# A change to a kernel

A Trainium2 kernel in Tile. Each change is traced through the code before it is run; then its result is given, and at the end why.

## The inputs

From the reference program:

~~~python
D_MODEL = 1024
BATCH = 1
SEQ = 2048
DEPTH = 1
CONV_CH = D_MODEL // 4
CONV_GROUPS = 4
CONV_WIDTH = 31
RET_VDIM = 64
RET_KDIM = RET_VDIM // 2
RET_HEADS = (3 * D_MODEL // 8) // RET_VDIM
RET_CHUNK = 128
ATT_HDIM = 64
ATT_HEADS = (3 * D_MODEL // 8) // ATT_HDIM
DILATED_BRANCHES = ((128, 1), (512, 4), (2048, 16))
ATT_BLOCK = 128
N_BUCKETS = 32
MAX_DISTANCE = 2048
D_FF = 4 * D_MODEL
EPS = 1e-6
ROPE_BASE = 10000.0
NEG_INF = -1e30
RET_W = RET_HEADS * RET_VDIM
ATT_W = ATT_HEADS * ATT_HDIM
MIX_W = CONV_CH + RET_W + ATT_W
IN_SIZES = (2 * CONV_CH, RET_HEADS * RET_KDIM, RET_HEADS * RET_KDIM, RET_W, RET_W, ATT_W, ATT_W, ATT_W)
IN_W = sum(IN_SIZES)
IN_SPLITS = [sum(IN_SIZES[:i + 1]) for i in range(len(IN_SIZES) - 1)]
kernel_name = "hybrid_conv_retention_dilated_attn"
F32 = jnp.float32
_drawn_inputs = setup_inputs
def setup_inputs(seed: int = 0) -> dict:
    key = jax.random.key(seed)
    ks = jax.random.split(key, 15)
    nrm = lambda k, shape: jax.random.normal(k, shape, F32)
    return {
        "x": nrm(ks[0], (BATCH, SEQ, D_MODEL)),
        "norm1_g": 1.0 + 0.02 * nrm(ks[1], (DEPTH, D_MODEL)),
        "w_in": nrm(ks[2], (DEPTH, D_MODEL, IN_W)) * D_MODEL ** -0.5,
        "conv_w": nrm(ks[3], (DEPTH, CONV_WIDTH, CONV_CH)) * CONV_WIDTH ** -0.5,
        "conv_b": 0.02 * nrm(ks[4], (DEPTH, CONV_CH)),
        "conv_g": 1.0 + 0.02 * nrm(ks[5], (DEPTH, CONV_CH)),
        "ret_g": 1.0 + 0.02 * nrm(ks[6], (DEPTH, RET_W)),
        "q_g": 1.0 + 0.02 * nrm(ks[7], (DEPTH, ATT_HDIM)),
        "k_g": 1.0 + 0.02 * nrm(ks[8], (DEPTH, ATT_HDIM)),
        "w_out": nrm(ks[9], (DEPTH, MIX_W, D_MODEL)) * MIX_W ** -0.5,
        "norm2_g": 1.0 + 0.02 * nrm(ks[10], (DEPTH, D_MODEL)),
        "w_ff1": nrm(ks[11], (DEPTH, D_MODEL, D_FF)) * D_MODEL ** -0.5,
        "w_ff2": nrm(ks[12], (DEPTH, D_FF, D_MODEL)) * D_FF ** -0.5,
        "rel_bias": 0.1 * nrm(ks[13], (N_BUCKETS, ATT_HEADS)),
    }
def setup_inputs(seed=0):
    import zlib
    import numpy as np
    out = dict(_drawn_inputs(seed))
    spreads = {}
    factors = {'norm1_g': 3.174,
     'conv_b': 19.315,
     'conv_g': 60.84,
     'ret_g': 7.328,
     'q_g': 8.0,
     'k_g': 8.0,
     'norm2_g': 10.65,
     'rel_bias': 23.417}
    for name, (base, spread) in spreads.items():
        noise = np.random.default_rng([zlib.crc32(name.encode()), seed]).standard_normal(out[name].shape)
        drawn = base * np.exp(spread * noise) if base else spread * noise
        out[name] = __import__('jax').numpy.asarray(drawn.astype(out[name].dtype))
    for name, factor in factors.items():
        out[name] = (out[name] * factor).astype(out[name].dtype)
    return out
~~~

## The kernel

This version passes the check below. Parts that the changes do not touch are left out, as marked.

~~~python
import math
from contextlib import ExitStack
import numpy as np
import concourse.bass as bass
from concourse import mybir
from concourse._compat import with_exitstack
F32 = mybir.dt.float32
F32R = mybir.dt.float32r
I32 = mybir.dt.int32
AF = mybir.ActivationFunctionType
ALU = mybir.AluOpType
AX = mybir.AxisListType
PSUM = bass.MemoryType.PSUM
DRAM = bass.MemoryType.DRAM
P = 128
D = 1024
KT = D // P
S = 2048
NT = S // P
FF = 4096
NF = FF // P
CONV = 256
TAPS = 31
HEADS = 6
W3 = 384
EPS = 1e-6
DILS = (1, 4, 16)
BIG = 1e30
TW = 384
HALF = 1024
GRP = 2
LEAD = 2
GAP = 2
WB = 8
LATER = 1000
CONV_A = (1, 0, 1, 0, 1)
CH = 512
@with_exitstack
def kernel_body(ctx, tc, x, xT, w_in, g1, g2, conv_w, conv_b, conv_g, ret_g, qk_g,
                             w_out, w_ff1, w_ff2, rel_bias, ident_c, bands_c, rope_c, decay_c,
                             causal_c, groups_c, outT):
    nc = tc.nc
    const = ctx.enter_context(tc.tile_pool(name="const", bufs=1))
    small = ctx.enter_context(tc.tile_pool(name="small", bufs=4))
    dram = ctx.enter_context(tc.tile_pool(name="dram", bufs=1, space=DRAM))
    qkT_d = [[dram.tile([P, 2, CH], F32, name=f"qkT_d{p}_{c}") for c in range(4)] for p in range(3)]
    v_d = dram.tile([S, W3], F32, name="v_d")
    o_d = [[dram.tile([S, 132], F32, name=f"o_d{b}_{p}") for p in range(3)] for b in range(3)]
    mix_d = [[dram.tile([P, HALF], F32, name=f"mix_d{k}_{h}") for h in range(2)] for k in range(KT)]
    band_d = dram.tile([HEADS * 3, P * TW], F32, name="band_d")
    def load_const(src, shape, name):
        t = const.tile(shape, F32, name=name)
        nc.sync.dma_start(out=t[:], in_=src)
        return t
    ident = load_const(ident_c, [P, P], "ident")
    ones = const.tile([P, 1], F32, name="ones")
    nc.vector.memset(ones[:], 1.0)
    g1t = load_const(g1, [P, KT], "g1t")
    g2t = load_const(g2, [P, KT], "g2t")
    rstd = const.tile([P, NT], F32, name="rstd")
    rhalf = const.tile([P, NT], F32, name="rhalf")
    power = const.tile([P, 1], F32, name="power")
    nc.vector.memset(power[:], -0.5)
    def rsqrt(y, x, n):
        nc.gpsimd.tensor_tensor(out=y, in0=x, in1=power[:].to_broadcast([P, n]), op=ALU.pow)
    def bc(ap, shape, axis):
        return ap.unsqueeze(axis).to_broadcast(shape)
    psA = ctx.enter_context(tc.tile_pool(name="psA", bufs=2, space=PSUM))
    consA = ctx.enter_context(tc.tile_pool(name="consA", bufs=1))
    stage = ctx.enter_context(tc.tile_pool(name="stage", bufs=3))
    proj = ExitStack()
    cv1 = proj.enter_context(tc.tile_pool(name="cv1", bufs=1))
    wp = proj.enter_context(tc.tile_pool(name="wp", bufs=48))
    hp = proj.enter_context(tc.tile_pool(name="hp", bufs=6))
    xp = proj.enter_context(tc.tile_pool(name="xp", bufs=2))
    first = ExitStack()
    rp = first.enter_context(tc.tile_pool(name="rp", bufs=2, side="right"))
    glu = ExitStack()
    cvw = glu.enter_context(tc.tile_pool(name="cvw", bufs=16, side="right"))
    cvp = glu.enter_context(tc.tile_pool(name="cvp", bufs=2, side="right"))
    def load_a(src, shape, name, pool=consA):
        t = pool.tile(shape, F32, name=name)
        nc.sync.dma_start(out=t[:], in_=src)
        return t
    def split_weights(c0, n, pool, tag):
        hi, lo = [], []
        for k0 in range(0, KT, 2):
            raw = stage.tile([P, 2, 512], F32, tag="raw", name=f"wraw{c0}_{k0}")
            nc.sync.dma_start(out=raw[:, :, :n],
                              in_=w_in[k0 * P:(k0 + 2) * P, c0:c0 + n].rearrange("(u p) c -> p u c", p=P))
            for u in range(2):
                k = k0 + u
                a = pool.tile([P, n], F32R, tag=tag, name=f"whi{c0}_{k}")
                b = pool.tile([P, n], F32R, tag=tag, name=f"wlo{c0}_{k}")
                nc.scalar.activation(out=a[:], in_=raw[:, u, :n], func=AF.Copy, scale=g1t[:, k:k + 1])
                nc.vector.scalar_tensor_tensor(out=b[:], in0=raw[:, u, :n], scalar=g1t[:, k:k + 1],
                                               in1=a[:].bitcast(F32), op0=ALU.mult, op1=ALU.subtract)
                hi.append(a)
                lo.append(b)
        return hi, lo
    xsrc = xT.rearrange("(k p) t -> p k t", p=P)
    def load_x(i):
        xs = xp.tile([P, KT, P], F32, tag="xs", name="xs")
        nc.sync.dma_start(out=xs[:], in_=xsrc[:, :, P * i:P * (i + 1)])
        return xs
    def load_xn(i):
        xn = cvp.tile([P, D], F32, tag="xn", name="xn", bufs=1)
        nc.sync.dma_start(out=xn[:], in_=x[i * P:(i + 1) * P, :])
        return xn
    def split_x(xs):
        hh = hp.tile([P, KT, P], F32R, tag="h", name="hh")
        hl = hp.tile([P, KT, P], F32R, tag="h", name="hl")
        nc.scalar.activation(out=hh[:], in_=xs[:], func=AF.Copy)
        nc.vector.tensor_tensor(out=hl[:], in0=xs[:], in1=hh[:].bitcast(F32), op=ALU.subtract)
        return hh, hl
    def gemm(ps, hs, ws):
        hh, hl = hs
        wh, wl = ws
        for k in range(KT):
            for m, (a, b) in enumerate(((hh, wh), (hh, wl), (hl, wh))):
                nc.tensor.matmul(ps, a[:, k, :], b[k][:], start=(k == 0 and m == 0), stop=(k == KT - 1 and m == 2))
    def bias_bands():
        rb = cv1.tile([33, HEADS], F32, name="rb")
        nc.vector.memset(rb[:], 1.0)
        nc.sync.dma_start(out=rb[0:32, :], in_=rel_bias)
        for b in range(3):
            bands = rp.tile([33, TW], F32, tag="rqk", name="bands")
            nc.sync.dma_start(out=bands[:], in_=bands_c[:, b, :])
            for h in range(HEADS):
                pb = psA.tile([P, 512], F32, tag="pt", name="pb")
                nc.tensor.matmul(pb[:, :TW], rb[:, h:h + 1].to_broadcast([33, P]), bands[:],
                                 start=True, stop=True)
                bt = rp.tile([P, TW], F32, tag="rtmp", name="bt")
# ... lines 134 to 137 left out
    def prefetch(i):
        hq[i] = split_x(x_first.pop(0) if x_first else load_x(i))
    w_conv = split_weights(0, 2 * CONV, cvw, "cw")
    xn_first = [load_xn(0)]
    x_first.append(load_x(1))
    xn_first.append(load_xn(1))
    w_ret = [split_weights(512 + g * W3, W3, wp, "w") for g in range(3)]
    bias_bands()
    cwt = load_a(conv_w, [P, 2, TAPS], "cwt", cv1)
    cbt = load_a(conv_b, [P, 2], "cbt", cv1)
    cgh = load_a(conv_g, [P, 2], "cgh", cv1)
    nc.vector.tensor_scalar(out=cgh[:], in0=cgh[:], scalar1=0.5, scalar2=None, op0=ALU.mult)
    grp = load_a(groups_c[:, 0:2], [P, 2], "grp", cv1)
    cbufs = []
# ... lines 152 to 159 left out
    st8 = consA.tile([P, 2, 64], F32, name="st8")
    nc.vector.memset(st8[:], 0.0)
    def conv_chunk(c):
        cbuf = cbufs[c]
        accs = [cv1.tile([P, CH], F32, tag=f"acc{j}", name=f"acc{j}")[:] for j in range(2)]
        for w in range(TAPS):
            for j in range(2):
                src = cbuf[:, j, w:w + CH]
                if w == 0:
                    nc.vector.tensor_scalar(out=accs[j], in0=src, scalar1=cwt[:, j, 0:1],
                                            scalar2=cbt[:, j:j + 1], op0=ALU.mult, op1=ALU.add)
                else:
                    nc.vector.scalar_tensor_tensor(out=accs[j], in0=src, scalar=cwt[:, j, w:w + 1],
                                                   in1=accs[j], op0=ALU.mult, op1=ALU.add)
            if w % 3 == 2:
                yield
        for _ in range(2):
            yield
        pm = psA.tile([P, 512], F32, tag="o", name="pm")
        for j in range(2):
            sq = cv1.tile([P, CH], F32, tag="tc", name="sqc")[:]
            nc.scalar.activation(out=sq, in_=accs[j], func=AF.Square)
            for q in range(4):
                nc.tensor.matmul(pm[:, (j * 4 + q) * 2:(j * 4 + q) * 2 + 2], sq[:, q * P:(q + 1) * P],
                                 grp[:], start=True, stop=True)
        ms = small.tile([P, 16], F32, tag="msc", name="msc", bufs=2)
        nc.vector.tensor_scalar(out=ms[:], in0=pm[:, 0:16], scalar1=EPS, scalar2=None, op0=ALU.add)
        rc = small.tile([P, 16], F32, tag="rc", name="rc", bufs=2)
        rsqrt(rc[:], ms[:], 16)
        for _ in range(2):
            yield
        for j in range(2):
            pr = psA.tile([P, 512], F32, tag="pt", name="pr")
            for q in range(4):
                for g in range(2):
                    cc = (j * 4 + q) * 2 + g
                    nc.tensor.matmul(pr[g * 64:(g + 1) * 64, q * P:(q + 1) * P],
                                     rc[:, cc:cc + 1].to_broadcast([P, 64]), ident[:],
                                     start=True, stop=True)
            hn = accs[j]
            nc.vector.scalar_tensor_tensor(out=hn, in0=accs[j], scalar=cgh[:, j:j + 1], in1=pr[:],
                                           op0=ALU.mult, op1=ALU.mult)
            th = cv1.tile([P, CH], F32, tag="tc", name="thc")[:]
# ... lines 203 to 205 left out
            nc.sync.dma_start(out=mix_d[j][c // 2][:, (c % 2) * CH:(c % 2 + 1) * CH], in_=th)
        yield
    def conv_part(i):
        hs = hq[i]
        xn = xn_first[i] if i < 2 else load_xn(i)
        ms = small.tile([P, 1], F32, tag="ms1", name="ms")
        nc.scalar.activation(out=xn[:], in_=xn[:], func=AF.Square, accum_out=ms[:])
        nc.vector.tensor_scalar(out=ms[:], in0=ms[:], scalar1=1.0 / D, scalar2=EPS, op0=ALU.mult, op1=ALU.add)
        rsqrt(rstd[:, i:i + 1], ms[:], 1)
        nc.vector.tensor_scalar(out=rhalf[:, i:i + 1], in0=rstd[:, i:i + 1], scalar1=0.5, scalar2=None,
                                op0=ALU.mult)
        ps = psA.tile([P, 512], F32, tag="mm", name="ps")
        gemm(ps[:], hs, w_conv)
        aa = cvp.tile([P, CONV], F32, tag="aa", name="aa")
        nc.scalar.activation(out=aa[:], in_=ps[:, 0:CONV], func=AF.Copy, scale=rhalf[:, i:i + 1])
        th = cvp.tile([P, CONV], F32, tag="th", name="th")
        nc.scalar.activation(out=th[:], in_=ps[:, CONV:2 * CONV], func=AF.Tanh, scale=rhalf[:, i:i + 1])
        nc.vector.scalar_tensor_tensor(out=aa[:], in0=th[:], scalar=1.0, in1=aa[:],
                                       op0=ALU.add, op1=ALU.mult)
        yield
        pt = psA.tile([P, 512], F32, tag="pt", name="ptc")
        for j in range(2):
            nc.tensor.transpose(pt[:, j * P:(j + 1) * P], aa[:, j * P:(j + 1) * P], ident[:])
        if i % 4 == 0:
            cbuf = cv1.tile([P, 2, TAPS - 1 + CH], F32, tag="cbuf", name="cbuf", bufs=2)
            if i == 0:
                nc.vector.memset(cbuf[:, :, 0:TAPS - 1], 0.0)
            else:
                nc.gpsimd.tensor_copy(out=cbuf[:, :, 0:TAPS - 1], in_=cbufs[-1][:, :, CH:CH + TAPS - 1])
            cbufs.append(cbuf)
        t0 = TAPS - 1 + (i % 4) * P
        nc.scalar.activation(out=cbufs[-1][:, :, t0:t0 + P],
                             in_=pt[:, 0:2 * P].rearrange("p (j t) -> p j t", j=2), func=AF.Copy)
        if i % 4 == 3:
            conv_work.append(conv_chunk(i // 4))
        yield
    def retain(i):
        hs = hq[i]
        rs = rstd[:, i:i + 1]
        rt = rp.tile([P, 2, 2, 32], F32, tag="rt", name="rt")
        nc.sync.dma_start(out=rt[:], in_=rope_c[i * P:(i + 1) * P])
        ps = psA.tile([P, 512], F32, tag="mm", name="ps")
        gemm(ps[:, :W3], hs, w_ret[0])
        raw = rp.tile([P, W3], F32, tag="raw", name="rraw", bufs=1)
        nc.scalar.activation(out=raw[:], in_=ps[:, :W3], func=AF.Copy, scale=rs)
        qk = rp.tile([P, W3], F32, tag="rqk", name="rqk")
        tmp = rp.tile([P, W3], F32, tag="rtmp", name="rtmp")
# ... lines 253 to 262 left out
        ps = psA.tile([P, 512], F32, tag="mm", name="ps")
        gemm(ps[:, :W3], hs, w_ret[1])
        vv = rp.tile([P, W3], F32, tag="rv", name="rv")
# ... lines 266 to 269 left out
        ps = psA.tile([P, 512], F32, tag="mm", name="ps")
        gemm(ps[:, :W3], hs, w_ret[2])
        sg = rp.tile([P, W3], F32, tag="rg", name="rg")
        th = rp.tile([P, W3], F32, tag="rtmp", name="rth")
# ... lines 274 to 278 left out
        pt = psA.tile([P, 512], F32, tag="pt", name="ptr")
# ... lines 280 to 282 left out
        kT = rp.tile([P, 2, P], F32, tag="rkT", name="rkT", bufs=1)
        nc.scalar.activation(out=kT[:, 0, :], in_=pt[:, P:2 * P], func=AF.Copy)
        nc.scalar.activation(out=kT[0:64, 1, :], in_=pt[0:64, 3 * P:4 * P], func=AF.Copy)
        qm = rp.tile([P, HEADS, P], F32, tag="rqm", name="rqm", bufs=1)
# ... lines 287 to 290 left out
        if i > 0:
            qT = rp.tile([P, 2, P], F32, tag="rqT", name="rqT", bufs=1)
# ... lines 293 to 295 left out
        sm = rp.tile([P, HEADS, P], F32, tag="rsm", name="rsm", bufs=1)
        for a, (h0, h1, n) in enumerate(((0, 4, P), (4, 6, 64))):
            sp = psA.tile([P, 512], F32, tag="s", name="rsp")
# ... lines 299 to 302 left out
        if i > 0:
            sd = rp.tile([P, HEADS, 64], F32, tag="rtmp", name="rsd")
# ... lines 305 to 309 left out
        po = psA.tile([P, 512], F32, tag="o", name="rpo")
# ... lines 311 to 316 left out
        if i < NT - 1:
            pk = psA.tile([P, 512], F32, tag="o", name="rpk")
# ... lines 319 to 329 left out
        sq = rp.tile([P, W3], F32, tag="rtmp", name="rsq")
        nc.scalar.activation(out=sq[:], in_=po[:, :W3], func=AF.Square)
        ss = small.tile([P, HEADS], F32, tag="rss", name="rss")
        nc.vector.tensor_reduce(out=ss[:], in_=sq[:].rearrange("p (h d) -> p h d", h=HEADS), axis=AX.X, op=ALU.add)
        nc.vector.tensor_tensor(out=ss[:], in0=ss[:], in1=decay[:, 2], op=ALU.mult)
        nc.vector.tensor_scalar(out=ss[:], in0=ss[:], scalar1=EPS, scalar2=None, op0=ALU.add)
        rr = small.tile([P, HEADS], F32, tag="rrr", name="rrr")
        rsqrt(rr[:], ss[:], HEADS)
        nc.vector.tensor_tensor(out=rr[:], in0=rr[:], in1=decay[:, 1], op=ALU.mult)
        ro = rp.tile([P, W3], F32, tag="ro", name="ro", bufs=1)
        nc.vector.tensor_tensor(out=ro[:].rearrange("p (h d) -> p h d", h=HEADS),
                                in0=po[:, :W3].rearrange("p (h d) -> p h d", h=HEADS),
                                in1=bc(rr[:], [P, HEADS, 64], 2), op=ALU.mult)
        nc.gpsimd.tensor_tensor(out=ro[:], in0=ro[:], in1=sg[:], op=ALU.mult)
        yield
        pt = psA.tile([P, 512], F32, tag="pt", name="ptr2")
        for p in range(3):
            nc.tensor.transpose(pt[:, p * P:(p + 1) * P], ro[:, p * P:(p + 1) * P], ident[:])
        rm = rp.tile([P, 3, P], F32, tag="rm", name="rm", bufs=1)
        nc.scalar.activation(out=rm[:], in_=pt[:, :W3].rearrange("p (a t) -> p a t", a=3), func=AF.Copy)
        t0 = (i % 8) * P
        for p in range(3):
            nc.sync.dma_start(out=mix_d[2 + p][i // 8][:, t0:t0 + P], in_=rm[:, p, :])
        yield
    conv_work = []
    def some_conv(n):
        at = tc.cur_priority
        tc.cur_priority = at + LATER
        while n and conv_work:
            if next(conv_work[0], "end") == "end":
                conv_work.pop(0)
            else:
                n -= 1
        tc.cur_priority = at
    conv_of = [conv_part(i) for i in range(NT)]
    ret_of = [retain(i) for i in range(NT)]
    def go(g, taps=0):
        next(g, None)
        some_conv(taps)
    prefetch(0)
# ... lines 370 to 398 left out
    def att_weights(g):
        w_att.append(split_weights(1664 + g * W3, W3, wp, "w"))
    prefetch(NT - 1)
    go(c1)
# ... lines 403 to 423 left out
    qkp = second.enter_context(tc.tile_pool(name="qkp", bufs=2, reuse_waits="tile"))
    def att_part(i):
        hs = hq[i]
        qk = []
        ss = small.tile([P, 2 * HEADS], F32, tag="ssq", name="ssq")
        for s in range(2):
            ps = psA.tile([P, 512], F32, tag="mm", name="ps")
            gemm(ps[:, :W3], hs, w_att[s])
            raw = qkp.tile([P, W3], F32, tag="raw", name="raw", bufs=4)
            nc.scalar.activation(out=raw[:], in_=ps[:, :W3], func=AF.Copy, scale=rstd[:, i:i + 1])
            sq = qkp.tile([P, W3], F32, tag="sqq", name="sqq")
            nc.scalar.activation(out=sq[:], in_=raw[:], func=AF.Square)
            nc.vector.tensor_reduce(out=ss[:, s * HEADS:(s + 1) * HEADS],
                                    in_=sq[:].rearrange("p (h d) -> p h d", h=HEADS), axis=AX.X, op=ALU.add)
            qk.append(raw)
            yield
        ms = small.tile([P, 12], F32, tag="ms12", name="ms12")
        nc.vector.tensor_scalar(out=ms[:], in0=ss[:], scalar1=1.0 / 64, scalar2=EPS,
                                op0=ALU.mult, op1=ALU.add)
        rq = small.tile([P, 12], F32, tag="rq", name="rq")
# ... lines 444 to 450 left out
        ps = psA.tile([P, 512], F32, tag="mm", name="ps")
        gemm(ps[:, :W3], hs, w_att[2])
        vt = qkp.tile([P, W3], F32, tag="vt", name="vt")
        nc.scalar.activation(out=vt[:], in_=ps[:, :W3], func=AF.Copy, scale=rstd[:, i:i + 1])
        nc.sync.dma_start(out=v_d[i * P:(i + 1) * P, :], in_=vt[:])
        yield
        for s in range(2):
            pt = psA.tile([P, 512], F32, tag="pt", name="ptq")
            for p in range(3):
                nc.tensor.transpose(pt[:, p * P:(p + 1) * P], qk[s][:, p * P:(p + 1) * P], ident[:])
            tt = qkp.tile([P, 3, P], F32, tag="tt", name="tt")
            nc.scalar.activation(out=tt[:], in_=pt[:, :W3].rearrange("p (a t) -> p a t", a=3), func=AF.Copy)
            for p in range(3):
                nc.sync.dma_start(out=qkT_d[p][i // 4][:, s, (i % 4) * P:(i % 4 + 1) * P], in_=tt[:, p, :])
        yield
    att_of = [att_part(i) for i in range(NT)]
    prefetch(0)
# ... lines 468 to 481 left out
    skp = stk.enter_context(tc.tile_pool(name="skp", bufs=1, side="right", reuse_waits="tile"))
    qs = [skp.tile([P, S], F32R, name=f"qs{h}") for h in range(2)]
    khi = [skp.tile([P, S], F32R, name=f"khi{h}") for h in range(2)]
    klo = [skp.tile([P, S], F32R, name=f"klo{h}") for h in range(2)]
    tabp = stk.enter_context(tc.tile_pool(name="tabp", bufs=1, side="right", reuse_waits="tile"))
    def band_table(p, b, full):
        w = 2 * P if full else P
        t = tabp.tile([P, 2, w], F32, tag=f"tab{b}", name="tab")
        for h in range(2):
            src = band_d[(2 * p + h) * 3 + b][127:127 + P * (TW - 1)].rearrange("(q w) -> q w", w=TW - 1)
            nc.sync.dma_start(out=t[:, h, :], in_=src[:, 2 * P - w:2 * P])
        return t
    def load_tables(p):
        return [band_table(p, b, b < 2) for b in range(3)]
    def build(p, c):
        cs = slice(c * CH, (c + 1) * CH)
        for h in range(2):
            raw = stage.tile([P, 2, CH], F32, tag="raw", name="qkraw")
            for u in range(2):
                nc.sync.dma_start(out=raw[u * 64:(u + 1) * 64], in_=qkT_d[p][c][h * 64:(h + 1) * 64])
            nc.scalar.activation(out=qs[h][:, cs], in_=raw[:, 0, :], func=AF.Copy)
            nc.scalar.activation(out=khi[h][:, cs], in_=raw[:, 1, :], func=AF.Copy)
            nc.gpsimd.tensor_tensor(out=qs[h][64:P, cs], in0=raw[64:P, 0, :], in1=qs[h][64:P, cs].bitcast(F32),
                                    op=ALU.subtract)
            nc.gpsimd.tensor_tensor(out=klo[h][:, cs], in0=raw[:, 1, :], in1=khi[h][:, cs].bitcast(F32),
                                    op=ALU.subtract)
    go(att_of[0])
    for i in range(2, NT):
# ... lines 510 to 514 left out
        go(att_of[i])
        if i % 4 == 1 and i > 4:
            build(0, i // 4 - 1)
        if i == 8:
# ... lines 519 to 524 left out
    lp = att.enter_context(tc.tile_pool(name="lp", bufs=4, side="right", reuse_waits="tile"))
    op = att.enter_context(tc.tile_pool(name="op", bufs=3, side="right", reuse_waits="tile"))
    cp = att.enter_context(tc.tile_pool(name="cp", bufs=2, side="right", reuse_waits="tile"))
    vp = att.enter_context(tc.tile_pool(name="vp", bufs=4, side="right", reuse_waits="tile"))
    actp = ctx.enter_context(tc.tile_pool(name="actp", bufs=16, reuse_waits="tile"))
    wcp = ctx.enter_context(tc.tile_pool(name="wcp", bufs=WB, reuse_waits="tile"))
    def split(src, pool, tag, shape):
        a = pool.tile(shape, F32R, tag=tag, name="hi_" + tag)
        b = pool.tile(shape, F32R, tag=tag, name="lo_" + tag)
        raw = stage.tile(shape, F32, tag="raw", name="rawc")
        nc.sync.dma_start(out=raw[:], in_=src)
        nc.scalar.activation(out=a[:], in_=raw[:], func=AF.Copy)
        nc.vector.tensor_tensor(out=b[:], in0=raw[:], in1=a[:].bitcast(F32), op=ALU.subtract)
        return a, b
    def load_mix(k, H):
        return split(mix_d[k][H][:], actp, "act", [P, HALF])
    def load_wout(d):
        return split(w_out[d], wcp, "w", [P, KT, P])
    turn = [0]
    def attend(tab, blocks, odst):
        orow = op.tile([P, 2, 132], F32, tag="orow", name="orow")
        w = tab.shape[2]
        one = all(len(v) == 1 for _, _, v in blocks)
        step = P if one else 256
        turn[0] += 1
        if one:
            sps = [psA.tile([P, 512], F32, tag=("s", "mm")[turn[0] % 2], name="sp")] * 2
            pts = [psA.tile([P, 512], F32, tag="pt", name="pt")] * 2
        else:
            sps = [psA.tile([P, 512], F32, tag=("s", "mm")[h], name="sp") for h in range(2)]
            pts = [psA.tile([P, 512], F32, tag="pt", name="pt") for _ in blocks]
        for h in range(2):
            sp = sps[h]
            o = h * 256 if one else 0
            for u, (qsl, ksl, vlist) in enumerate(blocks):
                c0, n = o + u * step, len(vlist) * P
                nc.tensor.matmul(sp[:, c0:c0 + n], qs[h][:, qsl], khi[h][:, ksl], start=True, stop=False)
                nc.tensor.matmul(sp[:, c0:c0 + n], qs[h][:, qsl], klo[h][:, ksl], start=False, stop=True)
        for h in range(2):
            sp = sps[h]
            o = h * 256 if one else 0
            for u, (qsl, ksl, vlist) in enumerate(blocks):
                nk = len(vlist)
                c0, n = o + u * step, nk * P
                lt = lp.tile([P, 256], F32, tag="lt", name="lt", bufs=8)
                nc.vector.tensor_tensor_reduce(out=lt[:, :n], in0=sp[:, c0:c0 + n], in1=tab[:, h, w - n:w],
                                               scale=1.0, scalar=3.0e38, op0=ALU.add, op1=ALU.min,
                                               accum_out=orow[:, u, 128 + h:129 + h])
                nc.scalar.activation(out=lt[:, :n], in_=lt[:, :n], func=AF.Exp, scale=-1.0,
                                     bias=orow[:, u, 128 + h:129 + h], accum_out=orow[:, u, 130 + h:131 + h])
                for c in range(nk):
                    q = (u * 2 + h) if one else h * nk + c
                    nc.tensor.transpose(pts[u][:, q * P:(q + 1) * P], lt[:, c * P:(c + 1) * P], ident[:])
        po = psA.tile([P, 512], F32, tag="o", name="po")
        for u, (qsl, ksl, vlist) in enumerate(blocks):
            nk = len(vlist)
            if u == 0 or not one:
                st = lp.tile([P, 512], F32, tag="st", name="st")
                n = 512 if one else 2 * nk * P
                if turn[0] % 2 == 0 if one else u == 0:
                    nc.scalar.activation(out=st[:, :n], in_=pts[u][:, :n], func=AF.Copy)
                else:
                    nc.vector.tensor_copy(out=st[:, :n], in_=pts[u][:, :n])
            for h in range(2):
                for c in range(nk):
                    q = (u * 2 + h) if one else h * nk + c
                    nc.tensor.matmul(po[:, u * P + h * 64:u * P + (h + 1) * 64], st[:, q * P:(q + 1) * P],
                                     vlist[c][:, h * 64:(h + 1) * 64], start=(c == 0), stop=(c == nk - 1))
        pv = po[:, 0:2 * P].rearrange("p (u c) -> p u c", u=2)
        if one:
            nc.vector.tensor_copy(out=orow[:, :, 0:P], in_=pv)
        else:
            nc.scalar.activation(out=orow[:, :, 0:P], in_=pv, func=AF.Copy)
        nc.sync.dma_start(out=odst, in_=orow[:])
    def combine(p, g):
        ot = cp.tile([P, 4, 3, 132], F32, tag="ot", name="ot", bufs=1)
        for b in range(3):
            nc.sync.dma_start(out=ot[:, :, b, :],
                              in_=o_d[b][p][g * CH:(g + 1) * CH, :].rearrange("(n k) c -> k n c", k=P))
        yield
        nm = ot[:, :, :, 128:130]
        mn = small.tile([P, 4, 2], F32, tag="mn", name="mn")
        nc.vector.tensor_reduce(out=mn[:], in_=nm.rearrange("p n b h -> p n h b"), axis=AX.X, op=ALU.min)
        e = small.tile([P, 4, 3, 2], F32, tag="e", name="e")
        for b in range(3):
            nc.vector.tensor_tensor(out=e[:, :, b, :], in0=mn[:], in1=nm[:, :, b, :], op=ALU.subtract)
        nc.scalar.activation(out=e[:], in_=e[:], func=AF.Exp)
        se = small.tile([P, 4, 3, 2], F32, tag="se", name="se")
        for b in range(3):
            nc.vector.tensor_tensor(out=se[:, :, b, :], in0=e[:, :, b, :], in1=ot[:, :, b, 130:132], op=ALU.mult)
        den = small.tile([P, 4, 2], F32, tag="den", name="den")
        nc.vector.tensor_reduce(out=den[:], in_=se[:].rearrange("p n b h -> p n h b"), axis=AX.X, op=ALU.add)
        nc.vector.reciprocal(out=den[:], in_=den[:])
        for b in range(3):
            nc.vector.tensor_tensor(out=e[:, :, b, :], in0=e[:, :, b, :], in1=den[:], op=ALU.mult)
        for n in range(4):
            ov = ot[:, n, :, 0:P].rearrange("p b (h d) -> p b h d", h=2)
            nc.vector.tensor_tensor(out=ov, in0=ov, in1=bc(e[:, n], [P, 3, 2, 64], 3), op=ALU.mult)
        mt = cp.tile([P, 4, P], F32, tag="mt", name="mt", bufs=1)
        nc.gpsimd.tensor_tensor(out=mt[:], in0=ot[:, :, 0, 0:P], in1=ot[:, :, 1, 0:P], op=ALU.add)
        nc.gpsimd.tensor_tensor(out=mt[:], in0=mt[:], in1=ot[:, :, 2, 0:P], op=ALU.add)
        yield
        pt = psA.tile([P, 512], F32, tag="o", name="ptm")
        for n in range(4):
            nc.tensor.transpose(pt[:, n * P:(n + 1) * P], mt[:, n, :], ident[:])
        mo = cp.tile([P, 512], F32, tag="mo", name="mo", bufs=1)
        nc.scalar.activation(out=mo[:], in_=pt[:], func=AF.Copy)
        nc.sync.dma_start(out=mix_d[5 + p][g // 2][:, (g % 2) * 512:(g % 2 + 1) * 512], in_=mo[:])
    todo = []
    def tick():
        for x in todo:
            x[0] -= 1
        due = [x for x in todo if x[0] <= 0]
        todo[:] = [x for x in todo if x[0] > 0]
        for x in due:
            x[1]()
    def add_combine(delay, p, g):
        c = combine(p, g)
        for n in range(3):
            todo.append([delay + n * GAP, lambda: next(c, None)])
    def attention(p):
        pc = slice(p * P, (p + 1) * P)
        tab1, tab4, tab16 = load_tables(p) if p else tabs
        v16 = v_d[:, pc].rearrange("(k r) c -> k r c", r=16)
        o16 = o_d[2][p].rearrange("(k r) c -> k r c", r=16)
        v4 = v_d[:, pc].rearrange("(m k r) c -> r k m c", k=P, r=4)
        o4 = o_d[1][p].rearrange("(m k r) c -> r k m c", k=P, r=4)
        v1 = v_d[:, pc].rearrange("(n k) c -> k n c", k=P)
        o1 = o_d[0][p].rearrange("(n k) c -> k n c", k=P)
        v16t = [None]
        def branch16(r0):
            if r0 % 4 == 0:
                v16t[0] = vp.tile([P, 4, P], F32, tag="v", name="v16")
                nc.sync.dma_start(out=v16t[0][:], in_=v16[:, r0:r0 + 4, :])
            blocks = []
            for r in (r0, r0 + 1):
                sl = slice(r, r + 16 * P - 15, 16)
                blocks.append((sl, sl, [v16t[0][:, r % 4, :]]))
            attend(tab16, blocks, o16[:, r0:r0 + 2, :])
        def branch4(half, r):
            m0 = 2 * half
            lo0 = max(m0 - 1, 0)
            vt = vp.tile([P, 4, P], F32, tag="v", name="v4")
            nc.sync.dma_start(out=vt[:, :m0 + 2 - lo0, :], in_=v4[r][:, lo0:m0 + 2, :])
            blocks = []
            for m in (m0, m0 + 1):
                lo = max(m - 1, 0)
                q0 = 512 * m + r
                blocks.append((slice(q0, q0 + 4 * P - 3, 4), slice(512 * lo + r, q0 + 4 * P - 3, 4),
                               [vt[:, mm - lo0, :] for mm in range(lo, m + 1)]))
            attend(tab4, blocks, o4[r][:, m0:m0 + 2, :])
        def branch1(n):
            n0 = max(n - 1, 0)
            vt = vp.tile([P, 4, P], F32, tag="v", name="v1")
            nc.sync.dma_start(out=vt[:, :n + 2 - n0, :], in_=v1[:, n0:n + 2, :])
            blocks = []
            for nn in (n, n + 1):
                lo = max(nn - 1, 0)
                blocks.append((slice(nn * P, (nn + 1) * P), slice(lo * P, (nn + 1) * P),
                               [vt[:, m - n0, :] for m in range(lo, nn + 1)]))
            attend(tab1, blocks, o1[:, n:n + 2, :])
        if p:
            todo.append([1, lambda: build(p, 2)])
            todo.append([4, lambda: build(p, 3)])
        else:
            build(0, 3)
        for r in range(4):
            branch4(0, r)
            tick()
        for n in range(0, 8, 2):
            branch1(n)
            tick()
        for r0 in range(0, 16, 2):
            branch16(r0)
            tick()
        add_combine(2, p, 0)
        add_combine(4, p, 1)
        if p < 2:
            todo.append([3, lambda: build(p + 1, 0)])
        for r in range(4):
            branch4(1, r)
            tick()
        for n in range(8, 16, 2):
            branch1(n)
            if p < 2 and n == 10:
                build(p + 1, 1)
            if n == 10:
                add_combine(2, p, 2)
            tick()
        add_combine(2, p, 3)
    mix0, wout0 = [], []
    def ahead(k, d):
        at = tc.cur_priority
        tc.cur_priority = at + LATER
        if k is not None:
            mix0.append(load_mix(k, 0))
        if d is not None:
            wout0.append(load_wout(d))
        tc.cur_priority = at
    for p in range(3):
        if p == 2:
            for k in range(7):
                todo.append([8 + 2 * k, lambda k=k: ahead(k, None)])
            todo.append([21, lambda: ahead(None, 0)])
            todo.append([23, lambda: ahead(None, 1)])
            todo.append([25, lambda: ahead(7, 2)])
        attention(p)
    while todo:
        tick()
    att.close()
    stk.close()
    x1p = ctx.enter_context(tc.tile_pool(name="x1p", bufs=8, side="right", reuse_waits="tile"))
    tp = ctx.enter_context(tc.tile_pool(name="tp", bufs=2, side="right", reuse_waits="tile"))
    hidp = ctx.enter_context(tc.tile_pool(name="hidp", bufs=8, side="right", reuse_waits="tile"))
    wxp = ctx.enter_context(tc.tile_pool(name="wxp", bufs=2, side="right", reuse_waits="tile"))
    turn = [0]
    def bank(name):
        turn[0] += 1
        return psA.tile([P, CH], F32, tag=("mm", "s", "pt", "o")[turn[0] % 4], name=name)
    def mm3(ps, w, wsel, act, csel, first, last):
        for m, (a, b) in enumerate(((0, 0), (0, 1), (1, 0))):
            nc.tensor.matmul(ps, w[a][wsel], act[b][csel], start=(first and m == 0), stop=(last and m == 2))
    for H in range(2):
        mix = mix0 if H == 0 else [load_mix(k, H) for k in range(KT)]
        x1, h2 = [], []
        ssum = [tp.tile([P, CH], F32, tag="ssum", name=f"ssum{c}") for c in range(2)]
        for d in range(KT):
            wo = wout0[d] if H == 0 and d < len(wout0) else load_wout(d)
            xt = x1p.tile([P, HALF], F32, tag="x1", name=f"x1_{d}")
            nc.sync.dma_start(out=xt[:], in_=xT[d * P:(d + 1) * P, H * HALF:(H + 1) * HALF])
            for c in range(2):
                cs = slice(c * CH, (c + 1) * CH)
                ps = bank("psc")
                for k in range(KT):
                    mm3(ps[:], wo, (slice(None), k, slice(None)), mix[k], (slice(None), cs), k == 0, k == KT - 1)
                nc.vector.tensor_tensor(out=xt[:, cs], in0=xt[:, cs], in1=ps[:], op=ALU.add)
                if d == 0:
                    nc.scalar.activation(out=ssum[c][:], in_=xt[:, cs], func=AF.Square)
                else:
                    sq = tp.tile([P, CH], F32, tag="sq", name="sq2")
                    nc.scalar.activation(out=sq[:], in_=xt[:, cs], func=AF.Square)
                    nc.gpsimd.tensor_tensor(out=ssum[c][:], in0=ssum[c][:], in1=sq[:], op=ALU.add)
            x1.append(xt)
        for k in range(KT):
            hh = actp.tile([P, HALF], F32R, tag="act", name=f"h2h{k}")
            hl = actp.tile([P, HALF], F32R, tag="act", name=f"h2l{k}")
            nc.scalar.activation(out=hh[:], in_=x1[k][:], func=AF.Copy, scale=g2t[:, k:k + 1])
            nc.vector.scalar_tensor_tensor(out=hl[:], in0=x1[k][:], scalar=g2t[:, k:k + 1],
                                           in1=hh[:].bitcast(F32), op0=ALU.mult, op1=ALU.subtract)
            h2.append((hh, hl))
        rb = tp.tile([P, HALF], F32, tag="rb", name="rb", bufs=1)
        for c in range(2):
            pm = bank("pm2")
            for q in range(4):
                nc.tensor.matmul(pm[:, q:q + 1], ssum[c][:, q * P:(q + 1) * P], ones[:], start=True, stop=True)
            ms = small.tile([P, 4], F32, tag="ms4", name="ms4")
            nc.vector.tensor_scalar(out=ms[:], in0=pm[:, 0:4], scalar1=1.0 / D, scalar2=EPS,
                                    op0=ALU.mult, op1=ALU.add)
            r2 = small.tile([P, 4], F32, tag="r2", name="r2")
            rsqrt(r2[:], ms[:], 4)
            pr = bank("pr2")
            for q in range(4):
                nc.tensor.matmul(pr[:, q * P:(q + 1) * P], r2[:, q:q + 1].to_broadcast([P, P]), ident[:],
                                 start=True, stop=True)
            nc.scalar.activation(out=rb[:, c * CH:(c + 1) * CH], in_=pr[:], func=AF.Copy)
        def ff1(g):
            hid, w2 = [], []
            for f in range(g * GRP, (g + 1) * GRP):
                w1 = split(w_ff1[f], wxp if f % GRP == 0 else wcp, "w", [P, KT, P])
                hh = hidp.tile([P, HALF], F32R, tag="hid", name="hidh")
                hl = hidp.tile([P, HALF], F32R, tag="hid", name="hidl")
                for c in range(2):
                    cs = slice(c * CH, (c + 1) * CH)
                    ps = bank("psf")
                    for k in range(KT):
                        mm3(ps[:], w1, (slice(None), k, slice(None)), h2[k], (slice(None), cs), k == 0, k == KT - 1)
                    r = tp.tile([P, CH], F32, tag="r", name="r")
                    nc.vector.scalar_tensor_tensor(out=r[:], in0=ps[:], scalar=0.0, in1=rb[:, cs],
# ... lines 803 to 805 left out
                    nc.vector.tensor_tensor(out=hl[:, cs], in0=r[:], in1=hh[:, cs].bitcast(F32), op=ALU.subtract)
                hid.append((hh, hl))
                w2.append(split(w_ff2[f * P:(f + 1) * P, :], wcp, "w", [P, D]))
            return hid, w2
        def ff2(g, hid, w2):
            for d in range(KT):
                for c in range(2):
                    cs = slice(c * CH, (c + 1) * CH)
                    ps = bank("pso")
                    for u in range(GRP):
                        mm3(ps[:], w2[u], (slice(None), slice(d * P, (d + 1) * P)), hid[u], (slice(None), cs),
                            u == 0, u == GRP - 1)
                    nc.vector.tensor_tensor(out=x1[d][:, cs], in0=x1[d][:, cs], in1=ps[:], op=ALU.add)
                if g == NF // GRP - 1:
                    nc.sync.dma_start(out=outT[d * P:(d + 1) * P, H * HALF:(H + 1) * HALF], in_=x1[d][:])
        ahead = ff1(0)
        for g in range(NF // GRP):
            cur = ahead
            if g + 1 < NF // GRP:
                ahead = ff1(g + 1)
            ff2(g, *cur)
def _shape_constants():
    ident = np.eye(P, dtype=np.float32)
    bands = np.zeros((33, 3, TW), np.float32)
    c = np.arange(TW)
    dist = 255 - c
    valid = (dist >= 0) & (dist <= P)
    for b, dil in enumerate(DILS):
        n = np.clip(dist, 0, P) * dil
        nf = np.maximum(n, 1).astype(np.float32)
# ... lines 836 to 840 left out
    inv = (1.0 / (np.float32(10000.0) ** np.linspace(0, 1, 16, dtype=np.float32))).astype(np.float32)
    ang = (np.arange(S, dtype=np.float32)[:, None] * inv[None, :]).astype(np.float64)
    cos, sin = np.repeat(np.cos(ang), 2, axis=1), np.repeat(np.sin(ang), 2, axis=1)
    sin[:, 0::2] *= -1.0
    ks = 32.0 ** -0.5
    rope = np.stack([np.stack([cos, cos * ks], 1), np.stack([sin, sin * ks], 1)], 1).astype(np.float32)
    lg = np.log(1.0 - 2.0 ** (-5.0 - np.arange(HEADS)))
    j = np.arange(P)[:, None] + 1.0
    decay = np.zeros((P, 4, HEADS), np.float32)
    decay[:, 0] = np.exp(-lg * j)
# ... lines 851 to 860 left out
    groups[64:, 1] = 1.0 / 64
    return ident, bands, rope, decay, causal, groups
def _layout(x, norm1_g, w_in, conv_w, conv_b, conv_g, ret_g, q_g, k_g, w_out, norm2_g, w_ff1, w_ff2, rel_bias):
    a = {}
# ... lines 865 to 871 left out
    a["conv_g"] = conv_g[0].reshape(2, P).T
    a["ret_g"] = np.broadcast_to(ret_g[0][None], (P, W3))
    a["qk_g"] = np.broadcast_to(np.stack([q_g[0], k_g[0]])[:, None], (2, P, 64))
    a["w_out"] = w_out[0].reshape(KT, P, KT, P).transpose(2, 1, 0, 3)
    a["w_ff1"] = w_ff1[0].reshape(KT, P, NF, P).transpose(2, 1, 0, 3)
    a["w_ff2"] = w_ff2[0]
    a["rel_bias"] = rel_bias
    for name, v in zip(("ident_c", "bands_c", "rope_c", "decay_c", "causal_c", "groups_c"), _shape_constants()):
        a[name] = v
    return {k: np.ascontiguousarray(v) for k, v in a.items()}
def kernel(**inputs):
    import concourse.bacc as bacc
# ... lines 884 to 887 left out
    args = [nc.dram_tensor(n, v.shape, mybir.dt.from_np(v.dtype), kind="ExternalInput").ap()
            for n, v in arrays.items()]
    out = nc.dram_tensor("outT", (D, S), F32, kind="ExternalOutput").ap()
    with tile.TileContext(nc, schedule_with_timeline_sim=True) as tc:
        kernel_body(tc, *args, out)
    r = run_bass_kernel_spmd(nc, [arrays], core_ids=[0])
    return np.ascontiguousarray(r.results[0]["outT"].T)[None]
~~~

## The check

Each version is built for the chip and then run in the instruction-level simulator with its race detector on. The run must end, and the outputs must be finite and agree with the reference within bounds. A version can fail by a data race, a semaphore race, a deadlock, NaN or inf, wrong values, a read of memory that it has not written, or a refusal by the build. The simulator fills memory that was never written with NaN and refuses most reads of bytes that still belong to an earlier tile. Tile gives a tile its slot at its first write; tiles of one tag take their slots in the order in which the code first writes them, while other ready work may be reordered; a deadlock over slots is found when the kernel is built.

## Change 1, to the kernel above

~~~diff
--- before.py
+++ after.py
@@ -31,6 +31,7 @@
 GRP = 2
 LEAD = 2
 GAP = 2
+AHEAD = 2
 WB = 8
 LATER = 1000
 CONV_A = (1, 0, 1, 0, 1)
@@ -547,12 +548,12 @@
         one = all(len(v) == 1 for _, _, v in blocks)
         step = P if one else 256
         turn[0] += 1
+        par = turn[0] % 2
+        lts = {}
         if one:
-            sps = [psA.tile([P, 512], F32, tag=("s", "mm")[turn[0] % 2], name="sp")] * 2
-            pts = [psA.tile([P, 512], F32, tag="pt", name="pt")] * 2
+            sps = [psA.tile([P, 512], F32, tag=("s", "mm")[par], name="sp")] * 2
         else:
             sps = [psA.tile([P, 512], F32, tag=("s", "mm")[h], name="sp") for h in range(2)]
-            pts = [psA.tile([P, 512], F32, tag="pt", name="pt") for _ in blocks]
         for h in range(2):
             sp = sps[h]
             o = h * 256 if one else 0
@@ -572,23 +573,37 @@
                                                accum_out=orow[:, u, 128 + h:129 + h])
                 nc.scalar.activation(out=lt[:, :n], in_=lt[:, :n], func=AF.Exp, scale=-1.0,
                                      bias=orow[:, u, 128 + h:129 + h], accum_out=orow[:, u, 130 + h:131 + h])
+                lts[h, u] = lt
+        yield
+        if one:
+            pts = [psA.tile([P, 512], F32, tag="pt", name="pt")] * 2
+        else:
+            pts = [psA.tile([P, 512], F32, tag="pt", name="pt") for _ in blocks]
+        for u, (qsl, ksl, vlist) in enumerate(blocks):
+            nk = len(vlist)
+            for h in range(2):
                 for c in range(nk):
                     q = (u * 2 + h) if one else h * nk + c
-                    nc.tensor.transpose(pts[u][:, q * P:(q + 1) * P], lt[:, c * P:(c + 1) * P], ident[:])
-        po = psA.tile([P, 512], F32, tag="o", name="po")
+                    nc.tensor.transpose(pts[u][:, q * P:(q + 1) * P], lts[h, u][:, c * P:(c + 1) * P], ident[:])
+        sts = []
         for u, (qsl, ksl, vlist) in enumerate(blocks):
             nk = len(vlist)
             if u == 0 or not one:
                 st = lp.tile([P, 512], F32, tag="st", name="st")
                 n = 512 if one else 2 * nk * P
-                if turn[0] % 2 == 0 if one else u == 0:
+                if par if one else u == 0:
                     nc.scalar.activation(out=st[:, :n], in_=pts[u][:, :n], func=AF.Copy)
                 else:
                     nc.vector.tensor_copy(out=st[:, :n], in_=pts[u][:, :n])
+            sts.append(st)
+        yield
+        po = psA.tile([P, 512], F32, tag="o", name="po")
+        for u, (qsl, ksl, vlist) in enumerate(blocks):
+            nk = len(vlist)
             for h in range(2):
                 for c in range(nk):
                     q = (u * 2 + h) if one else h * nk + c
-                    nc.tensor.matmul(po[:, u * P + h * 64:u * P + (h + 1) * 64], st[:, q * P:(q + 1) * P],
+                    nc.tensor.matmul(po[:, u * P + h * 64:u * P + (h + 1) * 64], sts[u][:, q * P:(q + 1) * P],
                                      vlist[c][:, h * 64:(h + 1) * 64], start=(c == 0), stop=(c == nk - 1))
         pv = po[:, 0:2 * P].rearrange("p (u c) -> p u c", u=2)
         if one:
@@ -596,6 +611,7 @@
         else:
             nc.scalar.activation(out=orow[:, :, 0:P], in_=pv, func=AF.Copy)
         nc.sync.dma_start(out=odst, in_=orow[:])
+        yield
     def combine(p, g):
         ot = cp.tile([P, 4, 3, 132], F32, tag="ot", name="ot", bufs=1)
         for b in range(3):
@@ -642,6 +658,15 @@
         c = combine(p, g)
         for n in range(3):
             todo.append([delay + n * GAP, lambda: next(c, None)])
+    flight = []
+    def unit(u):
+        if len(flight) == AHEAD:
+            next(flight[0])
+        if u is not None:
+            next(u)
+            flight.append(u)
+        if len(flight) > AHEAD or (u is None and flight):
+            next(flight.pop(0), None)
     def attention(p):
         pc = slice(p * P, (p + 1) * P)
         tab1, tab4, tab16 = load_tables(p) if p else tabs
@@ -660,7 +685,7 @@
             for r in (r0, r0 + 1):
                 sl = slice(r, r + 16 * P - 15, 16)
                 blocks.append((sl, sl, [v16t[0][:, r % 4, :]]))
-            attend(tab16, blocks, o16[:, r0:r0 + 2, :])
+            return attend(tab16, blocks, o16[:, r0:r0 + 2, :])
         def branch4(half, r):
             m0 = 2 * half
             lo0 = max(m0 - 1, 0)
@@ -672,7 +697,7 @@
                 q0 = 512 * m + r
                 blocks.append((slice(q0, q0 + 4 * P - 3, 4), slice(512 * lo + r, q0 + 4 * P - 3, 4),
                                [vt[:, mm - lo0, :] for mm in range(lo, m + 1)]))
-            attend(tab4, blocks, o4[r][:, m0:m0 + 2, :])
+            return attend(tab4, blocks, o4[r][:, m0:m0 + 2, :])
         def branch1(n):
             n0 = max(n - 1, 0)
             vt = vp.tile([P, 4, P], F32, tag="v", name="v1")
@@ -682,30 +707,30 @@
                 lo = max(nn - 1, 0)
                 blocks.append((slice(nn * P, (nn + 1) * P), slice(lo * P, (nn + 1) * P),
                                [vt[:, m - n0, :] for m in range(lo, nn + 1)]))
-            attend(tab1, blocks, o1[:, n:n + 2, :])
+            return attend(tab1, blocks, o1[:, n:n + 2, :])
         if p:
             todo.append([1, lambda: build(p, 2)])
             todo.append([4, lambda: build(p, 3)])
         else:
             build(0, 3)
         for r in range(4):
-            branch4(0, r)
+            unit(branch4(0, r))
             tick()
         for n in range(0, 8, 2):
-            branch1(n)
+            unit(branch1(n))
             tick()
         for r0 in range(0, 16, 2):
-            branch16(r0)
+            unit(branch16(r0))
             tick()
         add_combine(2, p, 0)
         add_combine(4, p, 1)
         if p < 2:
             todo.append([3, lambda: build(p + 1, 0)])
         for r in range(4):
-            branch4(1, r)
+            unit(branch4(1, r))
             tick()
         for n in range(8, 16, 2):
-            branch1(n)
+            unit(branch1(n))
             if p < 2 and n == 10:
                 build(p + 1, 1)
             if n == 10:
@@ -729,6 +754,11 @@
             todo.append([23, lambda: ahead(None, 1)])
             todo.append([25, lambda: ahead(7, 2)])
         attention(p)
+    while flight:
+        if len(flight) < AHEAD:
+            next(flight[0])
+        unit(None)
+        tick()
     while todo:
         tick()
     att.close()
~~~

### Trace

1. Hunks in order.
- `AHEAD = 2` is a new constant.
- `attend` gets `par` and `lts`. The `pt` tiles move out of the first part; the `s`/`mm` tags stay.
- After the Exp comes `yield`. The second part allocates the `pt` banks, transposes from `lts[h, u]`, and copies into `st` tiles kept in `sts`. ACT and DVE swap parity for the one-key case.
- After a second `yield` comes the third part: the `o` bank, matmuls from `sts[u]`, the copy to `orow`, the DMA to `odst`, and a last `yield`.
- `flight` and `unit(u)` are added.
- `branch16`, `branch4` and `branch1` return the generator, and their callers wrap it in `unit(...)`.
- A drain loop follows the three `attention(p)` calls.
- The `add_combine` calls and their delays are not in the diff.

2. `unit` by hand, with units numbered from 1.
- Call 1: `flight` is empty, part 1 of unit 1 runs, `flight=[1]`.
- Call 2: part 1 of unit 2, `flight=[1,2]`.
- Call 3: length 2, so `next(flight[0])` runs part 2 of unit 1. Then come part 1 of unit 3 and, with length 3 > 2, the pop and part 3 of unit 1.
- Call k therefore traces part 2 of k-2, part 1 of k, part 3 of k-2. The output DMA of unit k is traced in call k+2.
- Drain with `[71,72]`: `unit(None)` runs parts 2 and 3 of 71. Then length 1 < 2 gives part 2 of 72 by `next(flight[0])`, and `unit(None)` pops it for part 3. No unit is left unfinished.

3. Do the slots of `lt` suffice? `bufs=8`, four per unit. In call 4, part 2 of unit 2 reads its four for the last time before part 1 of unit 4 writes four. Units 3 and 4 then hold 8. The release needs only transposes traced earlier, so no slot cycle arises here.

4. `orow` has 3 slots in pool `op`. In call 4 the live ones are units 2, 3 and 4. Unit 4 takes the slot of unit 1, whose DMA `nc.sync.dma_start(out=odst, in_=orow[:])` was traced in call 3. The fit is exact.

5. The `v` tiles have 4 slots. The branch function runs before `unit`, so in call 4 the tiles of units 2, 3 and 4 are live, three at most. Branch 16 shares one tile between two units. `vlist` holds the access pattern itself, so replacing `v16t[0]` does not redirect an older unit. `st` has 4 slots and at most two are held from part 2 to part 3 of one unit.

6. PSUM: `s` and `mm` are read out inside part 1, `pt` inside part 2, and `o` inside part 3 or the last part of `combine`. No bank is held over a yield. The tags remain four with two banks each, the eight banks that the Trainium skill's page "PSUM — Partial Sum Buffer" gives per partition.

7. Indices. For one key block, `sts=[st, st]` and q = u*2+h covers 0..3, 512 columns, all transposed before the copy. Otherwise q = h*nk+c, and `n = 2*nk*P` columns are copied. `lts[h, u]` is set for all four pairs. `turn[0]` is read only in part 1 and kept in `par`. Apart from the one-key copy, where ACT and DVE swap, operands keep their engines and memories.

8. Do the tables or `qs`/`khi`/`klo` change under a delayed unit? They are read only in part 1, which is still traced in the call that replaced the old call. The `build` order against these reads is unchanged.

9. The other consumer is DRAM: `combine` reads `o_d[b][p][g * CH:(g + 1) * CH, :]`, while `odst` is now written two calls later. Per p, units 1-4 are branch4 half 0, 5-8 are branch1 n=0..6, 9-16 are branch16, 17-20 are branch4 half 1, and 21-24 are n=8,10,12,14.
- g=0: `add_combine(2, p, 0)` comes after the tick of call 16. The load is due at the second tick, after call 18, which has traced the DMA of unit 16. Rows 0..511 are complete.
- g=1: four ticks, after call 20. Complete.

10. g=2 needs rows 1024..1535 of all three branches. Branch1 n=10 has nn=10 and 11, rows 1280..1535, and is unit 22. `add_combine(2, p, 2)` is called after `unit(branch1(10))` and before that iteration's `tick()`. Its first entry starts at 2, becomes 1 at the tick of n=10, and 0 at the tick of n=12. The first `next(c, None)` thus runs right after call 23. Call 23 traced part 3 of unit 21 (n=8, rows 1024..1279). Part 3 of unit 22 is traced only in call 24.

11. Does something else order or supply those rows? For p=0, `o_d[0][0]` is a DRAM tile of its own, and rows 1280..1535 have only the writer n=10. Tracking by program order puts the `ot` load before the later write: a write-after-read edge, not a read-after-write one. The scheduler may not move the write ahead of that read. The same happens for p=1 and p=2, each with its own tile. The load therefore fetches 256 never-written rows on every schedule. Before the change `branch1(10)` issued its DMA inside the call, two ticks before the load.

12. g=3: `add_combine(2, p, 3)` comes after the tick of call 24. For p<2 the load follows call 26, which has traced unit 24. For p=2, the first drain turn finishes unit 71 and ticks, the second finishes 72 and ticks, and the load follows. This one holds.

13. Consequence of step 10: the unwritten rows hold the simulator's NaN fill. They enter `nm`, then `e`, `den` and `mix_d[5]`, so the damage would also reach the output. The lines left out are not needed for this.

14. Weighing: slots, banks, indices and the drain hold. One certain fault remains, the first load of `combine(0, 2)`, which reads rows 1280..1535 of `o_d[0][0]` before their only write. The event met first is that read of never-written memory; NaN is its consequence, and a report under that name is the nearest alternative. No race is expected, since the two accesses are ordered, only the wrong way round. The forecast is a failure by an unwritten read.

Verdict before the run: it reads memory that it has not written, or goes out of bounds (chance of passing: 3 in 100).

### Result

The version produced NaN or inf.

~~~text
NonfiniteError: o_d0_0_76 has 33792 nan elements, 50%
~~~

## Trying a fix

Steps 10 and 11 found this: `o_d0_0` is `o_d[0][0]`, 33792 is 256 rows of 132, and 50% is half the 512 rows of group 2. The load must follow the tick of call 24; delaying only `add_combine(2, p, 2)` leaves the pipeline intact.

~~~diff
--- before.py
+++ after.py
@@ -735,5 +735,5 @@
                 build(p + 1, 1)
             if n == 10:
-                add_combine(2, p, 2)
+                add_combine(AHEAD + 1, p, 2)
             tick()
         add_combine(2, p, 3)
~~~

The delay of 3 is counted down at the ticks of calls 22, 23 and 24, and call 24 has traced the DMA of unit 22. Group 2 now runs after calls 24, 26 and 28, group 3 after 26, 28 and 30. At shared ticks group 2 stands first in `todo`, so the single `ot` and `mt` slots are freed before reuse. Other groups already follow their writers. A deadlock or a numeric fault hidden by the NaN is the remaining, small risk. Chance of passing: 92 in 100.

The patched version passed the check.

The pass confirms that the later load has its writer and that no numeric fault lay behind the NaN; the patched version was not run on a chip. It cures the fault; group 2 starts one tick later. "must follow the tick of call 24": it must follow part 3 of unit 22, and runs in that tick. `add_combine(2, p, 0)` and `add_combine(2, p, 3)` stay literal and fit only `AHEAD` up to 2.

## Why change 1 failed

The rule comes from the code: a load traced before the only write of its bytes gets no write to wait for. In the original kernel `attend` ran whole inside `branch1(10)`, so the store always preceded the load.

A chip would be harmed too (not run): by the code's order the DMA would fetch whatever those HBM rows held, and `combine` would use it.

The trace in hindsight. The cause was reached exactly. Step 10 decided it: load "right after call 23", store "only in call 24"; step 11's "256 never-written rows" is the unwritten half that the result counts. The result reports NaN elements found in a DRAM tile, so step 14's "The forecast is a failure by an unwritten read" fits the mechanism, while the label is the one that step called "the nearest alternative". The deciding steps 10 and 11 hold, and so does the drain of step 12. Step 13's spread into `mix_d[5]` was not reached by a run. The patched version passed, and no second fault showed.

To carry over. When a change delays a producer's store by some calls in a software pipeline, recount every tick-based delay of a consumer that reads those DRAM rows, above all one queued in the middle of a loop, and then the readers of what that consumer writes.
